# A change to a kernel

A Trainium2 kernel in raw Bass. Each change is traced through the code before it is run; then its result is given, and at the end why.

## The inputs

From the reference program:

~~~python
D_MODEL = 1024
BATCH = 1
SEQ = 128
DEPTH = 1
DEC_BATCH = 1
DEC_SEQ = 512
PAST_LEN = 128
GRID_W = 64
EPS = 1e-6
HY_CH = 512
HY_SHORT = 3
HY_EMB = 33
HY_FILT_HID = 64
HY_MIN_DECAY = math.log(1e-2) / 1.5
HY_MAX_DECAY = math.log(1e-2) / 0.3
GLA_HEADS = 4
GLA_DK = 64
GLA_DV = 128
GLA_KEY = GLA_HEADS * GLA_DK
GLA_VAL = GLA_HEADS * GLA_DV
GLA_RANK = 16
GLA_GATE_NORM = 16.0
GLA_CHUNK = 64
MIX_W = HY_CH + GLA_VAL
IN_COLS = 3 * HY_CH + 2 * GLA_KEY + 2 * GLA_VAL + 2 * GLA_RANK
PEER_HEADS = 8
PEER_NKEYS = 128
PEER_EXPERTS = PEER_NKEYS * PEER_NKEYS
PEER_DQ = 256
PEER_TOPK = 16
PEER_BLOCK = 128
kernel_name = "hyena_gla_peer_diffusion_step"
~~~

The reference program's inputs, by name, type and shape:

~~~text
x_prompt: float32 [1, 128, 1024]
x_sample: float32 [1, 512, 1024]
state_gla: float32 [1, 1, 2, 4, 64, 128]
c: float32 [1, 1024]
c_ctx: float32 [1024]
w_ada: float32 [1, 1024, 6144]
b_ada: float32 [1, 6144]
norm_pre1: float32 [1, 1024]
norm_post1: float32 [1, 1024]
norm_pre2: float32 [1, 1024]
norm_post2: float32 [1, 1024]
w_in: float32 [1, 1024, 3104]
hy_conv_w: float32 [1, 3, 1536]
hy_conv_b: float32 [1, 1536]
hf_w1: float32 [1, 33, 64]
hf_b1: float32 [1, 64]
hf_w2: float32 [1, 64, 64]
hf_b2: float32 [1, 64]
hf_w3: float32 [1, 64, 1024]
hf_freq: float32 [1, 64]
hy_bias: float32 [1, 512]
gla_w2_f: float32 [1, 16, 256]
gla_b_f: float32 [1, 256]
gla_w2_b: float32 [1, 16, 256]
gla_b_b: float32 [1, 256]
gla_norm: float32 [1, 128]
w_out: float32 [1, 1024, 1024]
peer_wq: float32 [1, 1024, 2048]
peer_keys: float32 [1, 8, 2, 128, 128]
peer_u: float32 [1, 16384, 1024]
peer_v: float32 [1, 16384, 1024]
~~~

## The kernel

This version passes the check below. Parts that the changes do not touch are left out, as marked.

~~~python
import math
from contextlib import ExitStack
import numpy as np
import concourse.bass as bass
from concourse import mybir
ALU = mybir.AluOpType
ACT = mybir.ActivationFunctionType
AX_X = mybir.AxisListType.X
F32 = mybir.dt.float32
F32R = mybir.dt.float32r
U32 = mybir.dt.uint32
U16 = mybir.dt.uint16
BF16 = mybir.dt.bfloat16
P = 128
# ... lines 15 to 19 left out
NT = T // P
# ... lines 21 to 31 left out
W_V, W_OG, W_QK, W_LR = 2048, 2560, 1536, 3072
# ... lines 33 to 49 left out
ADA_1, ADA_2 = 4, 10
# ... lines 51 to 69 left out
MIX_ORDER = [("mix", 0), ("mix", 1), ("mix", 2), ("turn", 0), ("mix", 3), ("turn", 1), ("mix", 4), ("turn", 2),
             ("turn", 3), ("ada", 10), ("turn", 4), ("ada", 11)]
# ... lines 72 to 76 left out
def bass_hybrid_layer(nc, x, cvec, w_ada, w_in, w_out, w_q, cols, hfcols, hf_w1, hf_w2, hf_w3,
# ... lines 78 to 83 left out
    with ctx:
        base = 16 * KiB + 256
        def at(name, kib, shape, dt=F32):
            return nc.alloc_sbuf_tensor_at(name, shape, dt, offset=int(base + kib * KiB))
# ... lines 88 to 166 left out
        x1b = at("x1b", 60, [P, NT, D])
        yout = at("yout", 80, [P, NT, D])
        place = [203 * KiB]
        def small(name, shape, dt=F32):
            n = int(np.prod(shape[1:])) * 4
            t = nc.alloc_sbuf_tensor_at(name, shape, dt, offset=base + place[0])
            place[0] += (n + 31) // 32 * 32
            return t
        ident = small("ident", [P, 128])
        iota = small("iota", [P, 128])
        colv = small("colv", [P, C_ALL])
        mod = small("mod", [P, 6 * KD, 2])
        scale1 = small("scale1", [P, KD, 2])
        scale2 = small("scale2", [P, KD, 2])
        gcol = small("gcol", [P, 2, KD, 2])
        cs = small("cs", [P, KD, CG])
        pick = small("pick", [P, 2])
        cin = small("cin", [P, KD, 2])
        stat = small("stat", [P, 4, 24])
        er = small("er", [P, 4, NT])
        ones_m = small("ones_m", [P, 128])
        assert base + place[0] <= 229344, place
        w_lr = at("w_lr", 70, [P, KD, LRM])
        tabp = at("tabp", 199, [P, 4, 128])
        hbend = at("hbend", 201, [P, 4, NT])
        mask = at("mask", 201.25, [P, 2, 128])
        hfc = at("hfc", 202.25, [HID, 3])
        fw1 = at("fw1", 197, [EMB, HID])
        fw2 = at("fw2", 197.5, [HID, HID])
        modrow = at("modrow", 36, [P, 2, 512])
        zf = at("zf", 60, [EMB, T])
        ft = at("ft", 64, [HID, 2, T])
        gw2 = at("gw2", 183, [LRM, 256])
        gnrow = at("gnrow", 202.5, [P, 128])
        st_out = at("st_out", 36, [P, 2, 2, 128])
        sval = at("sval", 196, [P, NT, HP, 16])
        sidx = at("sidx", 33, [P, NT, HP, 16], U16)
        selw = at("selw", 188, [P, NT, 3, HK])
        work = at("work", 140, [P, 10, HK])
        itopf = at("itopf", 145, [P, HP, 16])
        ps = ctx.enter_context(nc.psum_tensor("ps", [P, 8, 512], F32))
        order = ["fa_p", "fa_s", "ada0", "fb_p", "fb_s", "ada1", "adc0", "ada2"]
        order += [f"fc{t}{d}" for t in range(NT) for d in "fb"]
        order += ["adc1", "ada3", "adc2", "adc3"]
        order += [f"kd{f}{d}" for f in range(KD_1) for d in "cs"]
        order += ["tr1_p0", "tr1_p1"] + [f"tr1_{k}" for k in range(KD)]
        order += [f"kd{f}{d}" for f in range(KD_1, NT) for d in "cs"]
        order += [f"hy{c}{s}" for c in range(3 * CT) for s in "ps"]
        order += [f"v{t}" for t in range(NT)]
        order += [f"zt{t}" for t in range(NT)]
        order += [f"zd{f}{d}" for f in range(NT) for d in "cs"]
        order += ["lrp", "lrs"]
# ... lines 219 to 232 stand in the diff
        for kind, t in MIX_ORDER:
            order += {"mix": [f"mx0{t}", f"mx1{t}"], "turn": [f"tr2_{t}0", f"tr2_{t}1"], "ada": [f"ada{t}"]}[kind]
        order += ["adc10", "adc11", "hr0", "hr1"]
        for h in range(HP):
            order += [f"q{h}p", f"q{h}s"]
            if h == 0:
                order += [f"gr1{s}{h_}" for s in range(2) for h_ in range(2)]
            else:
                order += [f"sc{h-1}p", f"sc{h-1}s"]
        order += [f"sc{HP-1}p", f"sc{HP-1}s"]
        unit = {u: n for n, u in enumerate(order)}
        assert len(unit) == len(order)
        bank_full = sem("bank_full")
        drained = [sem(f"drained{b}") for b in range(8)]
        def bank(u, a=0, b=512):
            return ps[:, unit[u] % 8, a:b]
        def wait_bank_free(eng, u):
            if unit[u] >= 8:
                eng.wait_ge(drained[unit[u] % 8], unit[u] // 8)
        def wait_unit(eng, u):
            eng.wait_ge(bank_full, unit[u] + 1)
        def drain_of(u):
            return drained[unit[u] % 8]
        def wait_drained(eng, u):
            eng.wait_ge(drained[unit[u] % 8], unit[u] // 8 + 1)
        ld_small = sem("ld_small")
        ld_filt = sem("ld_filt")
        ld_dec = sem("ld_dec")
        ld_x = sem("ld_x")
        ld_tab = sem("ld_tab")
        ld_tabi = sem("ld_tabi")
# ... lines 264 to 285 left out
        ln_done = sem("ln_done")
        hb_ready = sem("hb_ready")
        bc_ready = sem("bc_ready")
        er_ready = sem("er_ready")
        exp_done = sem("exp_done")
        qe_ready = sem("qe_ready")
        am_ready = sem("am_ready")
        am_used = sem("am_used")
        sp_ready = sem("sp_ready")
        spd_zero = sem("spd_zero")
        st_out_ready = sem("st_out_ready")
        o_ssq = sem("o_ssq")
        o_ms = sem("o_ms")
        o_rt = sem("o_rt")
        o_ready = sem("o_ready")
        gate_ready = sem("gate_ready")
        diag_ready = sem("diag_ready")
        mix_ssq = sem("mix_ssq")
        mix_ms = sem("mix_ms")
        mix_rt = sem("mix_rt")
        x1_ready = sem("x1_ready")
        x1_ssq = sem("x1_ssq")
        x1_ms = sem("x1_ms")
        x1_rt = sem("x1_rt")
        xn2_ready = sem("xn2_ready")
        h2_ready = sem("h2_ready")
        h2hi_ready = sem("h2hi_ready")
        h2lo_ready = sem("h2lo_ready")
        qwhi_ready = sem("qwhi_ready")
        qwlo_ready = sem("qwlo_ready")
        st_done = sem("st_done")
        seq_dve = sem("seq_dve")
# ... lines 318 to 324 stand in the diff
        def last_unit(l):
            kind, i = l
            if kind == "ada":
                return f"ada{i}"
            if kind == "out":
                return f"mx{i // 512}{NT - 1}"
            if kind == "q":
                return f"q{i // P + 3}s"
            return {0: "hy3s", 512: "hy7s", 1024: "hy11s", W_V: f"v{NT - 1}", W_OG: f"og{NT - 1}", W_QK: "qk3s"}[i]
        def wtile(l):
            return wring[:, wslot[l] % 3]
        def wait_w(eng, l):
            eng.wait_ge(w_landed[wslot[l] % 3], 16 * (wslot[l] // 3 + 1))
        scols = slice(LP, T)
        def seq_cols(s):
            return (0, LP) if s == "p" else (LP, T)
        x1_stored = sem("x1_stored")
        ld_x1 = sem("ld_x1")
        idx_ready = sem("idx_ready")
        u_gathered = [sem(f"u_gathered{b}") for b in range(GSLOT)]
        v_gathered = [sem(f"v_gathered{b}") for b in range(GSLOT)]
        dot_done = sem("dot_done")
        cur_ready = sem("cur_ready")
        dots_gelu = sem("dots_gelu")
        w0_ready = sem("w0_ready")
        y0_zero = sem("y0_zero")
        v_added = sem("v_added")
        s2_used = sem("s2_used")
        y_tile = sem("y_tile")
        g_stored = [sem(f"g_stored{b}") for b in range(2)]
        a_stored = [sem(f"a_stored{b}") for b in range(4)]
        u_landed = [sem(f"u_landed{b}") for b in range(4)]
# ... lines 357 to 383 left out
        stored = sem("stored")
        assert len(loads) % 3 == 0
# ... lines 386 to 395 left out
        def _(sp_):
# ... lines 397 to 406 left out
            def load_w(l):
                kind, i = l
                n = wslot[l]
                if n >= 3:
                    wait_unit(sp_, last_unit(loads[n - 3]))
                src, c0 = {"ada": (w_ada, 512 * i), "in": (w_in, i), "out": (w_out, i), "q": (w_q, i)}[kind]
                sp_.dma_start(wtile(l), src.rearrange("(k p) n -> p k n", p=P)[:, :, c0:c0 + 512]
                              ).then_inc(w_landed[n % 3], 16)
            for l in loads[0:3]:
# ... lines 416 to 420 left out
            for l in loads[3:5]:
# ... lines 422 to 430 left out
            for l in loads[5:11]:
# ... lines 432 to 438 left out
            for l in loads[11:wslot["ada", NADA - 1]]:
# ... lines 440 to 444 left out
            small_load(out_state.rearrange("o r (k h) d e -> (o h d) r k e", h=2), st_out[:], stored)
            for l in loads[wslot["ada", NADA - 1]:-1]:
# ... lines 447 to 449 left out
            load_w(loads[-1])
# ... lines 451 to 457 left out
            wait_unit(sp_, last_unit(loads[-3]))
# ... lines 459 to 473 left out
            def step_b(it, first):
                for b in range(NB_B):
# ... lines 476 to 482 left out
                    elif b == HALF:
                        store_g(it * 2, 0, 1)
                    elif b % HALF == HALF - 1:
# ... lines 486 to 522 left out
            for n, t in enumerate([0] + list(range(1, NT))):
                sp_.wait_ge(y_fin, n + 1)
                sp_.dma_start(out[t * P:(t + 1) * P, :], yout[:, t]).then_inc(stored, 16)
            sp_.wait_ge(stored, 16 * (NT + 1))
        @block.tensor
        def _(pe):
# ... lines 529 to 545 left out
            def ada(i):
                u = f"ada{i}"
                wait_w(pe, ("ada", i))
                wait_bank_free(pe, u)
                for k in range(KD):
                    g = k % 4
                    last = pe.matmul(bank(u)[CG * g:CG * (g + 1)], cs[:, k, :], wtile(("ada", i))[:, k, :],
                                     start=(k < 4), stop=(k >= KD - 4))
                last.then_inc(bank_full, 1)
            def ada_cols(i):
                u = f"adc{i}"
                pe.wait_ge(modrow_ready, i + 1)
                wait_bank_free(pe, u)
                for c in range(4):
                    last = pe.matmul(bank(u, 2 * c, 2 * c + 2), modrow[:, i % 2, c * P:(c + 1) * P], pick[:], start=True, stop=True)
                last.then_inc(bank_full, 1)
# ... lines 562 to 564 left out
            ada(0)
            pe.wait_ge(f_sin, 1)
            both("fb_p", "fb_s", HID, [(fw2[:], fh[:, 0, 0:LP], fh[:, 0, LP:T])])
            ada(1)
            pe.wait_ge(ld_small, 16 * 3)
            pe.wait_ge(const_ready, 3)
            ada_cols(0)
            ada(2)
# ... lines 573 to 578 left out
                              ).then_inc(bank_full, 1)
            ada_cols(1)
            ada(3)
            ada_cols(2)
            ada_cols(3)
            def spectrum(name, a_c, a_s, f0=0, f1=NT):
                for f in range(f0, f1):
                    for j, (d, a) in enumerate((("c", a_c), ("s", a_s))):
                        u = f"{name}{f}{d}"
                        wait_bank_free(pe, u)
                        if f == 0:
                            last = pe.matmul(bank(u), tabp[:, j], a(0), start=True, stop=True)
                        else:
                            for t in range(4):
                                last = pe.matmul(bank(u), tab[:, t, j, (f - 1) * P:f * P], a(1 + t),
                                                 start=(t == 0), stop=(t == 3))
                        last.then_inc(bank_full, 1)
            pe.wait_ge(ld_tab, 32)
            pe.wait_ge(kpm_ready, NT)
            spectrum("kd", lambda t: kp[:, t], lambda t: km[:, t], 0, KD_1)
            pe.wait_ge(ld_small, 16 * 3)
            pe.wait_ge(xn_ready, NT)
            for h in range(2):
                transposes(f"tr1_p{h}", [x_sb[:, 0, (4 * h + j) * P:(4 * h + j + 1) * P] for j in range(4)])
            for k in range(KD):
                transposes(f"tr1_{k}", [x_sb[:, t, k * P:(k + 1) * P] for t in range(1, NT)])
            spectrum("kd", lambda t: kp[:, t], lambda t: km[:, t], KD_1, NT)
            for k in range(KD):
                wait_drained(pe, f"tr1_{k}")
            for c in range(3 * CT):
                l = ("in", 512 * (c // 4))
                if c % 4 == 0:
# ... lines 611 to 619 stand in the diff
                        last = pe.matmul(bank(u), hT[:, k, rows(t)], wtile(l)[:, k, :], start=(k == 0), stop=(k == KD - 1))
                    last.then_inc(bank_full, 1)
            by_token("v", ("in", W_V))
            pe.wait_ge(z_ready, CT)
            for t in range(NT):
                transposes(f"zt{t}", [z[:, c, rows(t)] for c in range(CT)])
            for t in range(NT):
                wait_drained(pe, f"zt{t}")
            spectrum("zd", lambda t: zt[:, t], lambda t: zt[:, t])
            pe.wait_ge(ld_lr, 16 * 5)
            both("lrp", "lrs", LRM, [(w_lr[:, k, :], hT[:, k, 0:LP], hT[:, k, LP:T]) for k in range(KD)])
            pe.wait_ge(y_ready, NT)
            pe.wait_ge(ld_tabi, 16)
            for c in range(CT):
                cc = slice(c * P, (c + 1) * P)
                up, us = f"yi{c}p", f"yi{c}s"
                wait_bank_free(pe, up)
                pe.matmul(bank(up, 0, LP), Yc[:, 0, cc], tabp[:, 2], start=True, stop=False)
                pe.matmul(bank(up, 0, LP), Yn[:, 0, cc], tabp[:, 3], start=False, stop=True).then_inc(bank_full, 1)
                wait_bank_free(pe, us)
                for f in range(4):
                    pe.matmul(bank(us), Yc[:, 1 + f, cc], tab[:, f, 0, :], start=(f == 0), stop=False)
                    last = pe.matmul(bank(us), Yn[:, 1 + f, cc], tab[:, f, 1, :], start=False, stop=(f == 3))
                last.then_inc(bank_full, 1)
            wait_w(pe, ("in", W_QK))
            for c in range(4):
                both(f"qk{c}p", f"qk{c}s", P,
                     [(wtile(("in", W_QK))[:, k, c * P:(c + 1) * P], hT[:, k, 0:LP], hT[:, k, LP:T]) for k in range(KD)])
            pe.wait_ge(ld_gw, 32)
            for u in ("lrp", "lrs"):
                wait_drained(pe, u)
# ... lines 651 to 662 stand in the diff
            for c in range(NT):
                wait_drained(pe, f"kT{c}")
            for t in range(NT):
                wait_drained(pe, f"v{t}")
            for c, d in KV_ORDER:
                u = f"kv{c}{d}"
                wait_bank_free(pe, u)
                for kt in range(2):
                    last = pe.matmul(bank(u, kt * 256, kt * 256 + 256), keT[:, c, "fb".index(d) * 2 + kt, :],
                                     v_sb[:, c, kt * 256:kt * 256 + 256], start=True, stop=True)
                last.then_inc(bank_full, 1)
            def chunk_out(c):
                u = f"o{c}"
                pe.wait_ge(am_ready, c + 1)
                if c == 0:
                    pe.wait_ge(sp_ready, 1)
                wait_bank_free(pe, u)
                for kt in range(2):
                    pair = bank(u, 256 * kt, 256 * kt + 256)
                    if c:
                        for j in range(2):
                            pe.matmul(pair, eq[:, 2 * j + kt, rows(c)], spd[:, j, c - 1, kt].rearrange("p x e -> p (x e)"),
                                      start=(j == 0), stop=False, skip_group_check=True)
                    for h in (2 * kt, 2 * kt + 1):
                        hc = slice(h * P, (h + 1) * P)
                        last = pe.matmul(bank(u, h * P, (h + 1) * P), am[:, c % 2, 0, hc], v_sb[:, c, hc],
                                         start=(c == 0), stop=True, skip_group_check=True)
                last.then_inc(bank_full, 1)
            for c in range(NT):
                for x in range(2):
                    u = f"at{c}{x}"
                    r = slice(64 * x, 64 * x + 64)
                    wait_bank_free(pe, u)
                    for q in range(4):
# ... lines 697 to 702 stand in the diff
            def gate_rows(g):
                for n in range(4):
                    u = f"gr{g}{n // 2}{n % 2}"
                    pe.wait_ge(diag_ready, 4 * g + n + 1)
                    wait_bank_free(pe, u)
                    pe.matmul(bank(u), ones_m[:], diag[:, n % 2], start=True, stop=True).then_inc(bank_full, 1)
            gate_rows(0)
            for c in range(NT):
                pe.wait_ge(o_ready, c + 1)
                transposes(f"ot{c}", [o_sb[:, c, h * P:(h + 1) * P] for h in range(HEADS)])
            pe.wait_ge(hy_done, 2 * CT)
            for c in range(NT):
                wait_drained(pe, f"ot{c}")
            for h in range(2):
                wait_w(pe, ("out", 512 * h))
            for kind, t in MIX_ORDER:
                if kind == "mix":
                    for h in range(2):
                        u = f"mx{h}{t}"
                        wait_bank_free(pe, u)
                        for k in range(KD):
                            last = pe.matmul(bank(u), mixT[:, k, rows(t)], wtile(("out", 512 * h))[:, k, :],
                                             start=(k == 0), stop=(k == KD - 1))
                        last.then_inc(bank_full, 1)
                elif kind == "ada":
                    ada(t)
                else:
                    pe.wait_ge(xn2_ready, t + 1)
                    for h in range(2):
                        transposes(f"tr2_{t}{h}", [mix_sb[:, t, (4 * h + j) * P:(4 * h + j + 1) * P] for j in range(4)])
            for i in range(ADA_2, NADA):
                ada_cols(i)
# ... lines 735 to 768 left out
            for b in range(8):
                pe.wait_ge(drained[b], len([u for u in order if unit[u] % 8 == b]))
# ... lines 771 to 847 left out
        def _(dve):
# ... lines 849 to 880 left out
            def modulation(i):
                u = f"adc{i}"
                wait_unit(dve, u)
                seq_pair = bank(u, 0, 8).rearrange("p (c s) -> p c s", s=2)
                dve.tensor_tensor(mod[:, 4 * i:4 * i + 4, :], seq_pair,
                                  colv[:, C_BADA + 4 * i:C_BADA + 4 * i + 4].unsqueeze(2).broadcast_to([P, 4, 2]),
                                  ALU.add).then_inc(drain_of(u), 1)
                wait_drained(dve, u)
            dve.wait_ge(ld_small, 16 * 3)
            modulation(0)
# ... lines 891 to 906 left out
            for i in range(1, ADA_1):
                modulation(i)
# ... lines 909 to 954 left out
                seq(dve.tensor_tensor(Yc[:, f], ytmp[:, 0], ytmp[:, 1], ALU.subtract))
                dve.tensor_tensor(ytmp[:, 0], bank(uc), Kcs[:, f, 1], ALU.mult).then_inc(drain_of(uc), 1)
                dve.tensor_tensor(ytmp[:, 1], bank(us), Kcs[:, f, 0], ALU.mult).then_inc(drain_of(us), 1)
                wait_drained(dve, uc)
                wait_drained(dve, us)
                dve.tensor_tensor(Yn[:, f], ytmp[:, 0], ytmp[:, 1], ALU.add).then_inc(y_ready, 1)
                dve.wait_ge(y_ready, f + 1)
            n = 0
            for c in range(CT):
                for s in "ps":
                    u = f"yi{c}{s}"
                    c0, c1 = seq_cols(s)
                    wait_unit(dve, u)
                    dve.scalar_tensor_tensor(ytmp[:, n % 2, 0:c1 - c0], z[:, c, c0:c1], colv[:, C_HB + c:C_HB + c + 1],
                                             bank(u, 0, c1 - c0), ALU.mult, ALU.add).then_inc(drain_of(u), 1)
                    wait_drained(dve, u)
                    dve.tensor_tensor(mixT[:, c, c0:c1], ytmp[:, n % 2, 0:c1 - c0], x0[:, c, c0:c1],
                                      ALU.mult).then_inc(hy_done, 1)
                    n += 1
                    dve.wait_ge(hy_done, n)
            for j in range(4):
                for s in "ps":
                    u = f"la{j}{s}"
                    c0, c1 = seq_cols(s)
                    wait_unit(dve, u)
                    b = colv[:, C_GB + j:C_GB + j + 1]
                    dve.tensor_scalar(eq[:, j, c0:c1], bank(u, 0, c1 - c0), b, None, ALU.add)
                    dve.tensor_scalar(la[:, j, c0:c1], bank(u, 0, c1 - c0), b, 0.0, ALU.add, ALU.min
                                      ).then_inc(drain_of(u), 1)
            for s in "ps":
                wait_drained(dve, f"la3{s}")
# ... lines 986 to 993 stand in the diff
                    src, dst = la[:, j, c * P:(c + 1) * P], bc[:, j, c * P:(c + 1) * P]
                    if j >= 2:
                        src, dst = src[:, ::-1], dst[:, ::-1]
                    last = dve.tensor_tensor_scan(dst, ones_b, src, 0.0, ALU.mult, ALU.add)
            seq(last)
            bc4 = bc[:, :, :].rearrange("p j (c t) -> p j c t", t=P)
            seq(dve.tensor_scalar(hbend[:, 0:2], bc4[:, 0:2, :, P - 1], 0.5, None, ALU.mult))
            dve.tensor_scalar(hbend[:, 2:4], bc4[:, 2:4, :, 0], 0.5, None, ALU.mult).then_inc(hb_ready, 1)
            dve.wait_ge(hb_ready, 1)
            for j in range(4):
                last = dve.tensor_tensor(bc4[:, j], bc4[:, j], hbend[:, j].unsqueeze(2).broadcast_to([P, NT, P]), ALU.subtract)
            last.then_inc(bc_ready, 1)
            modulation(5)
            dve.wait_ge(exp_done, 1)
            for c in range(4):
                for s in "ps":
                    wait_drained(dve, f"qk{c}{s}")
            for j in range(2):
                dve.tensor_tensor(ek[:, 2 * j:2 * j + 2], ek[:, 2 * j:2 * j + 2], qk[:, 2:4], ALU.mult)
# ... lines 1013 to 1020 stand in the diff
            dve.wait_ge(spd_zero, 1)
            def before_chunk(j, c):
                for h in range(2):
                    r = slice(64 * h, 64 * h + 64)
                    last = dve.tensor_tensor(spd[r, j, c - 1, :, h], s_cur[r, j], er_of(r, j, c), ALU.mult)
                return last
            for c, d in KV_ORDER:
                u = f"kv{c}{d}"
                j = "fb".index(d)
                if c:
                    seq(before_chunk(j, c))
                wait_unit(dve, u)
                for h in range(2):
                    r = slice(64 * h, 64 * h + 64)
                    kv = bank(u)[r].rearrange("p (k x e) -> p k x e", k=2, x=2)[:, :, h, :]
                    if c:
                        last = dve.tensor_tensor(s_cur[r, j], kv, spd[r, j, c - 1, :, h], ALU.add)
                    else:
                        last = dve.tensor_tensor(st_out[r, j], kv, er_of(r, j, 0), ALU.mult)
                last.then_inc(drain_of(u), 1)
                wait_drained(dve, u)
                if c:
                    seq(dve.tensor_tensor(s_cur[:, j], s_cur[:, j], er_of(slice(0, P), j, c), ALU.mult))
                else:
                    dve.sem_inc(st_out_ready, 1)
            before_chunk(0, NT - 1)
            before_chunk(1, 1).then_inc(sp_ready, 1)
            for c in range(NT):
                if c >= 2:
                    wait_unit(dve, f"o{c - 2}")
                for x in range(2):
                    u = f"at{c}{x}"
                    wait_unit(dve, u)
                    for j in range(2):
                        last = dve.tensor_tensor(am[:, c % 2, j].rearrange("p (k x t) -> p k x t", x=2, t=P)[:, :, x],
                                                 bank(u, 256 * j, 256 * j + 256).rearrange("p (k t) -> p k t", t=P),
                                                 mask[:, j].unsqueeze(1).broadcast_to([P, 2, P]), ALU.mult)
                    last.then_inc(drain_of(u), 1)
                wait_drained(dve, f"at{c}0")
# ... lines 1060 to 1065 stand in the diff
            rsqrt_mean(1, NT * HEADS, DV, o_ms, o_rt)
            dve.wait_ge(gate_ready, NT)
            for c in range(NT):
                seq(dve.tensor_tensor(o_sb[:, c].rearrange("p (h e) -> p h e", e=DV), o_sb[:, c].rearrange("p (h e) -> p h e", e=DV),
                                      stat[:, 1, 4 * c:4 * c + 4].unsqueeze(2).broadcast_to([P, HEADS, DV]), ALU.mult))
                dve.tensor_tensor(o_sb[:, c], o_sb[:, c], og_sb[:, c], ALU.mult).then_inc(o_ready, 1)
            modulated(scale2, 4 * KD, C_PRE2)
            def gate_diagonals(g):
                c, w = ((2 * KD, C_POST1), (5 * KD, C_POST2))[g]
                seq(dve.tensor_tensor(gcol[:, g], mod[:, c:c + KD, :],
                                      colv[:, w:w + KD].unsqueeze(2).broadcast_to([P, KD, 2]), ALU.mult))
                for n in range(4):
                    s, h = n // 2, n % 2
                    if n >= 2:
                        wait_unit(dve, f"gr{g}{(n - 2) // 2}{n % 2}")
                    elif g:
                        wait_unit(dve, f"gr01{n}")
                    dve.tensor_tensor(diag[:, n % 2].rearrange("p (k n) -> p k n", n=P),
                                      ident[:].unsqueeze(1).broadcast_to([P, 4, P]),
                                      gcol[:, g, 4 * h:4 * h + 4, s].unsqueeze(2).broadcast_to([P, 4, P]),
                                      ALU.mult).then_inc(diag_ready, 1)
            def wait_gate_rows(g):
                for n in range(4):
                    wait_drained(dve, f"gr{g}{n // 2}{n % 2}")
            gate_diagonals(0)
            dve.wait_ge(ld_xr, 16)
            wait_gate_rows(0)
            def rsqrt_of(v, ms, rt, n):
                dve.tensor_scalar(v, v, 1.0 / D, EPS, ALU.mult, ALU.add).then_inc(ms, 1)
                dve.wait_ge(rt, n)
                seq(dve.reciprocal(v, v))
            def mixed(t):
# ... lines 1098 to 1117 left out
            for kind, t in MIX_ORDER:
                if kind != "ada":
                    (mixed if kind == "mix" else turned)(t)
            for i in range(ADA_2, NADA):
                modulation(i)
# ... lines 1123 to 1133 left out
            def best_experts(t):
# ... lines 1135 to 1142 left out
                seq(last)
                for h in range(PH):
                    c_ = cand[:, h]
                    b0, b1 = best[:, 16 * h:16 * h + 8], best[:, 16 * h + 8:16 * h + 16]
                    seq(dve.max(b0, c_))
                    seq(dve.match_replace(crep[:], b0, c_, NEG))
                    dve.max_index(pos[:, 16 * h:16 * h + 8], b0, c_)
                    seq(dve.max(b1, crep[:]))
                    seq(dve.max_index(pos[:, 16 * h + 8:16 * h + 16], b1, crep[:]))
                bv = best.rearrange("p (h k) -> p h k", k=TOPK)
                seq(dve.tensor_tensor(selw[:, t, 2].rearrange("p (h k) -> p h k", k=TOPK), bv,
                                      bv[:, :, 0:1].broadcast_to([P, PH, TOPK]), ALU.subtract))
                sh = [work[:, 2 + j].bitcast(U32) for j in range(4)]
                ra, rb, tmp = work[:, 6], work[:, 7], work[:, 8]
                for j in range(4):
                    last = dve.tensor_scalar(sh[j], pos, 4 - j, None, ALU.logical_shift_right)
                seq(last)
                seq(dve.scalar_tensor_tensor(ra, sh[1], -2.0, sh[0], ALU.add, ALU.max))
                seq(dve.scalar_tensor_tensor(ra, sh[2], -8.0, ra, ALU.add, ALU.max))
                seq(dve.scalar_tensor_tensor(ra, sh[3], -24.0, ra, ALU.add, ALU.max))
                seq(dve.tensor_scalar(rb, ra, 8.0, 16.0, ALU.mult, ALU.add))
                seq(dve.scalar_tensor_tensor(rb, ra, 16.0, rb, ALU.mult, ALU.min))
                for m, c in ((4.0, 32.0), (2.0, 48.0)):
                    seq(dve.tensor_scalar(tmp, ra, m, c, ALU.mult, ALU.add))
                    seq(dve.tensor_tensor(rb, rb, tmp, ALU.min))
                seq(dve.tensor_tensor(rb, pos, rb, ALU.subtract))
                i4 = itopf[:].rearrange("p (h w) k -> p h w k", w=2)
                for j, rank in enumerate((ra, rb)):
                    seq(dve.tensor_tensor(oneh[:], rank.unsqueeze(2).broadcast_to([P, HK, 16]),
                                          iota[:, 0:16].unsqueeze(1).broadcast_to([P, HK, 16]), ALU.is_equal))
                    o4 = oneh[:].rearrange("p (h k) a -> p h k a", k=TOPK)
                    seq(dve.tensor_tensor(o4, o4, i4[:, :, j, :].unsqueeze(2).broadcast_to([P, PH, TOPK, 16]), ALU.mult))
                    seq(dve.tensor_reduce(selw[:, t, j], oneh[:], AX_X, ALU.add))
            dve.wait_ge(h2lo_ready, NT)
            for h in range(HP):
                up, us = f"sc{h}p", f"sc{h}s"
                wait_unit(dve, up)
                dve.tensor_copy(scores[:, 0, h], bank(up, 0, NKEYS)).then_inc(drain_of(up), 1)
                wait_unit(dve, us)
                dve.tensor_copy(scores[:, 1:NT, h], bank(us).rearrange("p (t n) -> p t n", n=NKEYS)).then_inc(drain_of(us), 1)
                wait_drained(dve, up)
                wait_drained(dve, us)
                for t in range(T_EARLY):
                    best_keys(t, h)
            wait_gate_rows(1)
            best_experts(0)
            seq(dve.scalar_tensor_tensor(work[:, 9], selw[:, 0, 0], float(NKEYS), selw[:, 0, 1], ALU.mult, ALU.add))
            dve.tensor_copy(idx0[:], work[:, 9]).then_inc(idx_ready, 1)
            for t in range(T_EARLY, NT):
                for h in range(HP):
                    best_keys(t, h)
            for t in range(1, NT):
                best_experts(t)
            dve.sem_inc(topk_exp_in, 1)
            dve.wait_ge(topk_exp, 1)
            for t in range(NT):
                ev = selw[:, t, 2].rearrange("p (h k) -> p h k", k=TOPK)
                seq(dve.tensor_reduce(work[:, 2, 0:PH], ev, AX_X, ALU.add))
                seq(dve.reciprocal(work[:, 2, 0:PH], work[:, 2, 0:PH]))
                norm = work[:, 2, 0:PH].unsqueeze(2).broadcast_to([P, PH, TOPK])
                if t == 0:
                    seq(dve.tensor_tensor(gate0[:].rearrange("p (h k) -> p h k", k=TOPK), ev, norm, ALU.mult))
                else:
                    dve.tensor_tensor(ev, ev, norm, ALU.mult).then_inc(sel_ready, 1)
                    dve.wait_ge(sel_ready, t)
            for d in range(NTD):
                dd = slice(d * P, (d + 1) * P)
                dve.wait_ge(cl_full, d + 1)
# ... lines 1211 to 1302 left out
        def _(act):
# ... lines 1304 to 1311 left out
            def mod_row(i):
                if i >= 2:
                    wait_unit(act, f"adc{i - 2}")
                move(f"ada{i}", modrow[:, i % 2])
                wait_drained(act, f"ada{i}")
                act.sem_inc(modrow_ready, 1)
# ... lines 1318 to 1320 left out
            for layer in range(2):
                act.wait_ge(f_arg, layer + 1)
                act.activation(fh[:, layer], ft[:, 0], ACT.Sin).then_inc(f_sin, 1)
                mod_row(layer)
            mod_row(2)
            act.wait_ge(ld_x, 16)
            for t in range(NT):
                if t:
                    act.wait_ge(ssq1, t)
                act.activation(Kscr[:], x_sb[:, t], ACT.Square,
                               accum_out=stat[:, 0, t:t + 1]).then_inc(ssq1, 1)
            act.wait_ge(ms1, 1)
            act.activation(stat[:, 0, 0:NT], stat[:, 0, 0:NT], ACT.Sqrt).then_inc(rt1, 1)
            for i in range(3, ADA_1):
                mod_row(i)
            for f in range(NT):
                for j, d in enumerate("cs"):
                    move(f"kd{f}{d}", Kcs[:, f, j])
            for c in range(3 * CT):
                dst = (x0, x1, z)[c // CT]
                for s in "ps":
                    u = f"hy{c}{s}"
                    c0, c1 = seq_cols(s)
                    wait_unit(act, u)
                    act.activation(dst[:, c % CT, c0:c1], bank(u, 0, c1 - c0), ACT.Identity,
                                   bias=colv[:, C_CB + c:C_CB + c + 1],
                                   scale=colv[:, C_CW + 3 * CT + c:C_CW + 3 * CT + c + 1]).then_inc(hyc1, 1)
            for t in range(NT):
                move(f"v{t}", v_sb[:, t])
            for t in range(NT):
                move(f"zt{t}", zt[:, t])
            act.wait_ge(y_ready, NT)
            for s in "ps":
                c0, c1 = seq_cols(s)
                u = f"lr{s}"
                move(u, lr_sb[:, c0:c1], bank(u, 0, c1 - c0)[0:LRM])
            act.wait_ge(hy_done, 2 * CT)
            for c in range(4):
                for s in "ps":
# ... lines 1360 to 1381 stand in the diff
                    act.activation(osq[:, h], bank(f"o{c}", h * DV, (h + 1) * DV), ACT.Square,
                                   accum_out=stat[:, 1, 4 * c + h:4 * c + h + 1]).then_inc(o_ssq, 1)
                    act.wait_ge(o_ssq, 4 * c + h + 1)
                move(f"o{c}", o_sb[:, c])
            act.wait_ge(o_ms, 1)
            act.activation(stat[:, 1, 0:NT * HEADS], stat[:, 1, 0:NT * HEADS], ACT.Sqrt).then_inc(o_rt, 1)
            def gate_rows(g):
                for n in range(4):
                    s, h = n // 2, n % 2
                    move(f"gr{g}{s}{h}", (g1row, g2row)[g][:, s, h * 512:(h + 1) * 512])
            gate_rows(0)
            for c in range(NT):
                move(f"ot{c}", mixT[:, CT:KD, c * P:(c + 1) * P], bank(f"ot{c}").rearrange("p (h t) -> p h t", t=P))
            def mixed(t):
                for h in range(2):
                    u = f"mx{h}{t}"
                    wait_unit(act, u)
                    seq(act.activation(sq_scr[:, 0:512], bank(u), ACT.Square, accum_out=stat[:, 2, 8 + 2 * t + h:9 + 2 * t + h]))
                    act.activation(mix_sb[:, t, h * 512:(h + 1) * 512], bank(u), ACT.Copy).then_inc(drain_of(u), 1)
                    wait_drained(act, u)
                act.sem_inc(mix_ssq, 1)
                act.wait_ge(mix_ms, t + 1)
                act.activation(stat[:, 2, t:t + 1], stat[:, 2, t:t + 1], ACT.Sqrt).then_inc(mix_rt, 1)
                act.wait_ge(x1_ready, t + 1)
                act.activation(sq_scr[:], x_sb[:, t], ACT.Square, accum_out=stat[:, 3, t:t + 1]).then_inc(x1_ssq, 1)
                act.wait_ge(x1_ms, t + 1)
                act.activation(stat[:, 3, t:t + 1], stat[:, 3, t:t + 1], ACT.Sqrt).then_inc(x1_rt, 1)
            def turned(t):
                for h in range(2):
                    wait_drained(act, f"tr2_{t}{h}")
                act.activation(h2hi[:, :, t * P:(t + 1) * P], h2T[:, :, t * P:(t + 1) * P], ACT.Copy).then_inc(h2hi_ready, 1)
            for kind, t in MIX_ORDER:
                if kind == "ada":
                    if t == ADA_2:
                        act.wait_ge(stored, 16)
                    mod_row(t)
                else:
                    (mixed if kind == "mix" else turned)(t)
            for h in range(2):
                move(f"hr{h}", h2row[:, h * 512:(h + 1) * 512])
            def split_q(h):
                l = ("q", 512 * (h // 4))
                if h % 4 == 0:
                    wait_w(act, l)
                if h >= 2:
                    wait_unit(act, f"q{h - 2}s")
                act.activation(qwhi[:, h % 2], wtile(l)[:, :, (h % 4) * P:(h % 4 + 1) * P], ACT.Copy).then_inc(qwhi_ready, 1)
            act.wait_ge(h2lo_ready, NT)
            split_q(0)
            for h in range(HP):
                if h + 1 < HP:
                    split_q(h + 1)
                if h >= 2:
                    wait_unit(act, f"sc{h - 2}s")
                for a, s in enumerate("ps"):
                    u = f"q{h}{s}"
                    move(u, qbuf[:, h % 2, a * TH:(a + 1) * TH], bank(u, 0, TH))
                if h == 0:
                    gate_rows(1)
            def split_u(n, b, first):
                act.wait_ge(u_landed[b % 4], n_round(n, b))
                if not (first and b < 2):
                    act.wait_ge(h_full, n - 1)
                    act.wait_ge(ulo_ready, n - 1)
                act.activation(uhi[:, b % 2], uraw[:, b % 4], ACT.Copy).then_inc(uhi_ready, 1)
            def n_round(n, b):
                return (n - b % 4) * 4 + 16
            def gelu(n, b, first):
                act.wait_ge(h_full, n + 1)
# ... lines 1451 to 1526 left out
        def _(pool):
# ... lines 1528 to 1531 left out
            for t in range(NT):
                wait_drained(pool, f"og{t}")
# ... lines 1534 to 1632 left out
    data = {
        "x": np.concatenate([a["x_prompt"][0], a["x_sample"][0]]),
        "cvec": np.stack([columns(a["c_ctx"]), columns(a["c"][0])], 2),
        "w_ada": a["w_ada"][0], "w_in": a["w_in"][0], "w_out": a["w_out"][0], "w_q": a["peer_wq"][0],
        "cols": np.concatenate(cols, 1),
        "hfcols": np.stack([a["hf_b1"][0], a["hf_b2"][0], a["hf_freq"][0]], 1),
# ... lines 1639 to 1662 left out
~~~

## The check

Each version is built for the chip and then run in the instruction-level simulator with its race detector on. The run must end, and the outputs must be finite and agree with the reference within bounds. A version can fail by a data race, a semaphore race, a deadlock, NaN or inf, wrong values, a read of memory that it has not written, or a refusal by the build. The simulator fills memory that was never written with NaN and refuses most reads of bytes that still belong to an earlier tile. The race detector takes semaphore waits and drains, with what follows from them, as order. Queue order serves between TensorE's matmuls and transposes, except in the row-tile case below; on another engine it does not order a compute instruction's write after an earlier compute instruction's read, whatever the distance. It also counts as data races, when nothing orders them, two engines on one PSUM bank and 32-partition quadrant, reads included; two matmuls from different row tiles of one tiling mode into one bank and quadrant; and two Pool instructions in which different Q7 cores both read or both write the same 16 partitions, the cores being counted from each operand's start partition. A wait on an engine's compute instruction covers its earlier compute instructions. Most reads of SBUF or PSUM bytes last written under another tensor's name are refused, padding included.

## Change 1, to the kernel above

~~~diff
--- before.py
+++ after.py
@@ -219,14 +219,12 @@
         order += [f"yi{c}{s}" for c in range(CT) for s in "ps"]
         order += [f"qk{c}{s}" for c in range(4) for s in "ps"]
         order += [f"la{j}{s}" for j in range(4) for s in "ps"]
-        for i in range(ADA_1, ADA_2):
-            order += [f"ada{i}"] + ([f"adc{i - 1}"] if i > ADA_1 else [])
-        order += [f"adc{ADA_2 - 1}"]
-        order += [f"og{t}" for t in range(NT)]
+        order += ["ada4", "ada5", "og0", "og1", "adc4", "adc5", "ada6", "ada7", "og2", "og3", "og4", "adc6", "adc7"]
         order += [f"kT{c}" for c in range(NT)]
         order += [f"kv{c}{d}" for c, d in KV_ORDER]
         for c in range(NT):
-            order += [f"at{c}0", f"at{c}1"] + ([f"o{c - 1}"] if c else [])
+            order += [f"at{c}0", f"at{c}1"] + {0: ["ada8"], 1: ["ada9"], 2: ["adc8"], 3: ["adc9"]}.get(c, [])
+            order += [f"o{c - 1}"] if c else []
         order += [f"o{NT - 1}"]
         order += [f"gr0{s}{h}" for s in range(2) for h in range(2)]
         order += [f"ot{c}" for c in range(NT)]
@@ -318,7 +316,7 @@
         seq_act = sem("seq_act")
         loads = []
         loads += [("ada", i) for i in range(ADA_1)] + [("in", 0), ("in", 512), ("in", 1024), ("in", W_V), ("in", W_QK)]
-        loads += [("ada", i) for i in range(ADA_1, ADA_2)] + [("in", W_OG), ("out", 0), ("out", 512)]
+        loads += [("ada", 4), ("ada", 5), ("in", W_OG)] + [("ada", i) for i in range(6, ADA_2)] + [("out", 0), ("out", 512)]
         loads += [("ada", i) for i in range(ADA_2, NADA)]
         loads += [("q", 512 * i) for i in range(4)]
         wslot = {l: n for n, l in enumerate(loads)}
@@ -611,9 +609,9 @@
                     wait_w(pe, l)
                 both(f"hy{c}p", f"hy{c}s", P,
                      [(wtile(l)[:, k, (c % 4) * P:(c % 4 + 1) * P], hT[:, k, 0:LP], hT[:, k, LP:T]) for k in range(KD)])
-            def by_token(name, l):
+            def by_token(name, l, tiles=range(NT)):
                 wait_w(pe, l)
-                for t in range(NT):
+                for t in tiles:
                     u = f"{name}{t}"
                     wait_bank_free(pe, u)
                     for k in range(KD):
@@ -651,12 +649,16 @@
             for j in range(4):
                 r = slice(LRB * (j // 2), LRB * (j // 2) + RANK)
                 both(f"la{j}p", f"la{j}s", P, [(gw2[r, (j % 2) * P:(j % 2 + 1) * P], lr_sb[r, 0:LP], lr_sb[r, LP:T])])
-            for i in range(ADA_1, ADA_2):
-                ada(i)
-                if i > ADA_1:
-                    ada_cols(i - 1)
-            ada_cols(ADA_2 - 1)
-            by_token("og", ("in", W_OG))
+            ada(4)
+            ada(5)
+            by_token("og", ("in", W_OG), range(2))
+            ada_cols(4)
+            ada_cols(5)
+            ada(6)
+            ada(7)
+            by_token("og", ("in", W_OG), range(2, NT))
+            ada_cols(6)
+            ada_cols(7)
             pe.wait_ge(qe_ready, 1)
             for c in range(NT):
                 transposes(f"kT{c}", [ek[:, j, rows(c)] for j in range(4)])
@@ -697,6 +699,10 @@
                         last = pe.matmul(bank(u, q * P, (q + 1) * P), ek[r, q, rows(c)], eq[r, q, rows(c)],
                                          start=True, stop=True)
                     last.then_inc(bank_full, 1)
+                if c < 2:
+                    ada(8 + c)
+                elif c < 4:
+                    ada_cols(6 + c)
                 if c:
                     chunk_out(c - 1)
             chunk_out(NT - 1)
@@ -986,8 +992,7 @@
             dve.scalar_tensor_tensor(eq[:], la[:], -2.0, eq[:], ALU.mult, ALU.add).then_inc(ax_ready, 1)
             dve.wait_ge(ln_done, 1)
             seq(dve.tensor_tensor(la[:], la[:], eq[:], ALU.subtract))
-            for i in range(4, 5):
-                modulation(i)
+            modulation(4)
             ones_b = ones_m[:, 0:P]
             for j in range(4):
                 for c in range(NT):
@@ -1013,8 +1018,8 @@
             for j in range(2):
                 last = dve.tensor_tensor(eq[:, 2 * j:2 * j + 2], eq[:, 2 * j:2 * j + 2], qk[:, 0:2], ALU.mult)
             last.then_inc(qe_ready, 1)
-            for i in range(6, ADA_2):
-                modulation(i)
+            modulation(6)
+            modulation(7)
             dve.wait_ge(ld_state, 16)
             def er_of(r, j, c):
                 return er[r, 2 * j:2 * j + 2, c].unsqueeze(2).broadcast_to([r.stop - r.start, 2, P])
@@ -1060,6 +1065,8 @@
                 wait_drained(dve, f"at{c}1")
                 dve.tensor_tensor(am[:, c % 2, 0], am[:, c % 2, 0], am[:, c % 2, 1], ALU.add).then_inc(am_ready, 1)
                 dve.wait_ge(am_ready, c + 1)
+                if c >= 3:
+                    modulation(5 + c)
             for c in range(NT):
                 wait_drained(dve, f"o{c}")
             dve.wait_ge(o_ssq, NT * HEADS)
@@ -1360,22 +1367,25 @@
                     c0, c1 = seq_cols(s)
                     u = f"qk{c}{s}"
                     move(u, qk[:, c, c0:c1], bank(u, 0, c1 - c0), scale=DK ** -0.5 if c < 2 else 1.0)
+            mod_row(4)
+            mod_row(5)
             act.wait_ge(ax_ready, 1)
             seq(act.activation(eq[:], eq[:], ACT.Exp, scale=-1.0))
             act.activation(eq[:], eq[:], ACT.Ln, bias=1.0).then_inc(ln_done, 1)
-            for i in range(4, 7):
-                mod_row(i)
             act.wait_ge(hb_ready, 1)
             act.activation(er[:], hbend[:], ACT.Exp, scale=1 / GATE_NORM).then_inc(er_ready, 1)
             act.wait_ge(bc_ready, 1)
             act.activation(ek[:], bc[:], ACT.Exp, scale=-1 / GATE_NORM)
             act.activation(eq[:], bc[:], ACT.Exp, scale=1 / GATE_NORM).then_inc(exp_done, 1)
-            for i in range(7, ADA_2):
-                mod_row(i)
             for t in range(NT):
                 move(f"og{t}", og_sb[:, t], func=ACT.Silu)
+                if t == 1:
+                    mod_row(6)
+                    mod_row(7)
             for c in range(NT):
                 move(f"kT{c}", keT[:, c].rearrange("p j n -> p (j n)"))
+            mod_row(8)
+            mod_row(9)
             for c in range(NT):
                 wait_unit(act, f"o{c}")
                 for h in range(HEADS):
~~~

### Trace

1. Hunks, in the diff's order.
 - `order`: ada4..ada9, adc4..adc9 and og0..og4 are interleaved anew. ada8, ada9, adc8 and adc9 move among the `at`/`o` units.
 - `loads`: `("in", W_OG)` moves to index 11, and ada6..9 take indices 12..15.
 - `by_token`: gains a `tiles` argument.
 - PE: the ada/og sequence is rewritten, and `ada(8 + c)` and `ada_cols(6 + c)` are placed in the `at` loop.
 - DVE: `modulation(4)` is written out. `modulation(6)` and `modulation(7)` stay after `qe_ready`. `modulation(5 + c)` comes for c = 3, 4 in the mask loop.
 - ACT: `mod_row(4)` and `(5)` go before `ax_ready`, `(6)` and `(7)` after og1, and `(8)` and `(9)` after the kT moves.
 Touched: the PSUM banks, `drained`, `bank_full`, `modrow_ready`, `modrow` and the `wring` slots.

2. Does the PE issue order match `order`? Count la0p as 0. la takes 0..7, then ada4 8, ada5 9, og0 10, og1 11, adc4 12, adc5 13, ada6 14, ada7 15, og2..4 16..18, adc6 19, adc7 20, kT 21..25, kv 26..35. Then at00 36, at01 37, ada8 38, at10 39, at11 40, ada9 41, o0 42, at20 43, at21 44, adc8 45, o1 46, at30 47, at31 48, adc9 49, o2 50, at40 51, at41 52, o3 53, o4 54. PE issues `ada(8)`, `ada(9)` at c=0,1 and `ada_cols(8)`, `ada_cols(9)` at c=2,3, each before `chunk_out(c - 1)`. The two agree, so `bank_full` counts name the right units.

3. Can the first part deadlock? og4 (18) needs og0 (10) drained by ACT, whose og0 move comes after `bc_ready`. DVE reaches `bc_ready` through `modulation(4)`, which needs adc4 (12), already issued before og4. adc4 needs `modrow_ready` 5, given by `mod_row(4)` ahead of `ax_ready`. For their banks, ada6 and ada7 (14, 15) need only la3 drained. adc6 (19) needs og1 (11) drained and `modrow_ready` 7, both given by ACT after `exp_done`. adc7 (20) needs adc4 drained, and kT0 (21) needs adc5 drained, which DVE does before its `exp_done` wait. No cycle.

4. Can the late part deadlock? ACT waits ada8 (38) and ada9 (41) before touching o0 (42), and both are issued earlier. o1 (46) needs ada8 drained, already passed by ACT. o2 (50) needs o0 drained by ACT, with no wait on a later unit. o3 (53) needs adc8 (45) drained: DVE runs `modulation(8)` at c=3, after `am_ready` 4, and waits only o1 (46) before that. gr0 at 57 needs adc9 (49) drained, done at DVE c=4. This closes too.

5. Weight slots: W_OG is load 11, slot 2. Load 14 (ada8) reuses slot 2 after `last_unit` = og4, and load 12 (ada6) reuses slot 0 after ada4. ada6 is consumed at 14, after `load_w` waited only ada4's unit. ada7 (13, slot 1) waits ada5. ada8 and ada9 (14, 15) wait og4 and ada7. out0 (16) waits ada7, out512 (17) waits ada8, ada10 (18) waits ada9. W_OG stays resident for og0..og4. Every load wait precedes its consumer, so this is consistent.

6. `modrow` halves among themselves: `mod_row(i)` waits `adc{i - 2}` by `wait_unit`. `mod_row(6)` waits adc4 (12), and `mod_row(8)` waits adc6 (19). Reads of the half are finished before it is overwritten.

7. `modrow` against other tensors: `modrow = at("modrow", 36, [P, 2, 512])` covers 4096 bytes, 36 to 40 KiB. `st_out = at("st_out", 36, [P, 2, 2, 128])` covers 2048 bytes, 36 to 38 KiB. Half `modrow[:, 0]` is also 2048 bytes at 36 KiB, so it is exactly `st_out`. Which even rows run around the life of `st_out`? In the old order ada4..ada9 ended before kT and kv, and the next row, ada10, is guarded by `if t == ADA_2: act.wait_ge(stored, 16)`. Now `mod_row(8)` writes `modrow[:, 0]` after the kT moves, once ada8 (38) is full.

8. Who writes `st_out`? DVE does, in the c=0 kv units (within 26..35), `dve.tensor_tensor(st_out[r, j], kv, er_of(r, j, 0), ALU.mult)`. SP reads it by `small_load(out_state..., st_out[:], stored)`. ada8 waits unit 30 drained and at00/at01 wait 28 and 29, so the DVE writes may be ordered before the ACT write, depending on `KV_ORDER`, which is left out. Is the SP read ordered before it? `mod_row(8)` waits adc6, ada8 and then its own drain. None of these follows the store's completion, and no `stored` wait stands before it.

9. Does the SP queue order the store ahead by position? The store stands after `for l in loads[11:wslot["ada", NADA - 1]]`, that is loads 11..18. Load 18 (ada10) waits `last_unit(loads[15])` = ada9, unit 41. So the store is issued only after ada9 is full, while ACT's overwrite is released by ada8 at 38. Lines 440 to 444 are left out, but an extra wait there cannot make ACT wait for the store.

10. Is the opposite order guaranteed, ACT write before DMA read? ada9 (41) waits bank 33, a kv unit drained by DVE, and nothing from ACT's ada8 move. Only o1 (46) needs that drain. So in the printed lines ACT's write and the DMA's read of 36 to 38 KiB are unordered. The Trainium skill's architecture page says engines run in parallel and synchronize only through semaphores, so different positions in different streams give nothing. If ACT wins, `out_state` would also carry ada8's row and the bytes would stand under another name.

11. `mod_row(9)` uses 38 to 40 KiB, outside `st_out`. PSUM: at{c}0 and at{c}1 remain in separate banks, and ada8 waits for its bank drained, so no collision is added.

12. Ranking: bank order, semaphores and weight slots hold. The shared bytes of `modrow[:, 0]` and `st_out` are unguarded on every schedule, because the `stored` wait now covers ada10 but not ada8. The forecast is a data race between ACT's ada8 copy and the state store; a refused read of renamed bytes is the next most likely report.

Verdict before the run: it fails with a data race (chance of passing: 4 in 100).

### Result

The version read memory that it had not written, or went out of bounds.

~~~text
RuntimeError: Attempt to read data for sbuf tensor st_out_153 (id: 110) accessed memory that's potentially conflicting with
  - modrow_148 (line 87, 
~~~

## Trying a fix

Steps 7 to 10 found this fault. The refused read is of `st_out_153` (id 110), likely by the state store; `modrow_148` (line 87, then the message is cut) is the conflicting name, which fits row 8. A repair must keep row 8 off half 0 until `stored`.

~~~diff
--- before.py
+++ after.py
@@ -330,4 +330,6 @@
                 return f"q{i // P + 3}s"
             return {0: "hy3s", 512: "hy7s", 1024: "hy11s", W_V: f"v{NT - 1}", W_OG: f"og{NT - 1}", W_QK: "qk3s"}[i]
+        def mod_half(i):
+            return 1 if i == ADA_2 - 2 else i % 2
         def wtile(l):
             return wring[:, wslot[l] % 3]
@@ -556,5 +558,5 @@
                 wait_bank_free(pe, u)
                 for c in range(4):
-                    last = pe.matmul(bank(u, 2 * c, 2 * c + 2), modrow[:, i % 2, c * P:(c + 1) * P], pick[:], start=True, stop=True)
+                    last = pe.matmul(bank(u, 2 * c, 2 * c + 2), modrow[:, mod_half(i), c * P:(c + 1) * P], pick[:], start=True, stop=True)
                 last.then_inc(bank_full, 1)
             pe.wait_ge(ld_filt, 16 * 5)
@@ -1319,6 +1321,7 @@
             def mod_row(i):
                 if i >= 2:
-                    wait_unit(act, f"adc{i - 2}")
-                move(f"ada{i}", modrow[:, i % 2])
+                    back = 1 if ADA_2 - 2 <= i < ADA_2 else 2
+                    wait_unit(act, f"adc{i - back}")
+                move(f"ada{i}", modrow[:, mod_half(i)])
                 wait_drained(act, f"ada{i}")
                 act.sem_inc(modrow_ready, 1)
@@ -1386,5 +1389,4 @@
                 move(f"kT{c}", keT[:, c].rearrange("p j n -> p (j n)"))
             mod_row(8)
-            mod_row(9)
             for c in range(NT):
                 wait_unit(act, f"o{c}")
@@ -1394,4 +1396,6 @@
                     act.wait_ge(o_ssq, 4 * c + h + 1)
                 move(f"o{c}", o_sb[:, c])
+                if c == 0:
+                    mod_row(9)
             act.wait_ge(o_ms, 1)
             act.activation(stat[:, 1, 0:NT * HEADS], stat[:, 1, 0:NT * HEADS], ACT.Sqrt).then_inc(o_rt, 1)
~~~

Half 0 now holds no row between row 6 and the guarded row 10, so `st_out` keeps its bytes. Rows 7, 8 and 9 share half 1, each waiting for the previous `adc`. The new risk is a cycle: `mod_row(9)` needs adc8 (45), whose bank needs at01 (37), while adc9 (49) needs ada9 drained; that closes. A left-out tensor over 38 to 40 KiB remains possible, though the change already wrote there. Chance of passing: 85 in 100.

The patched version passed the check.

The patched version passed, so half 1 works for row 8; it was not run on a chip. This cures the fault. It gives up the early copy of row 9, which now waits for adc8 and follows the o0 move. One wording needs correcting: "A repair must" names one way, since disjoint addresses would also serve. "The previous `adc`" is the last one to read half 1: adc5 for row 7, adc7 for row 8 and adc8 for row 9.

## Why change 1 failed

Tensors that share bytes need the last reader of one to finish before the other is written, and the Trainium skill's architecture page says engines synchronize only through semaphores. Before the change, rows ada4 to ada9 were copied ahead of the kT moves, and `act.wait_ge(stored, 16)` held ada10.

A chip would be harmed (not run): nothing holds the copy of row 8 into `modrow[:, 0]` until the store has read `st_out`, so `out_state` could carry the ada8 row.

The trace in hindsight. Steps 7 to 10 found the right pair. Step 12 went wrong with "The forecast is a data race between ACT's ada8 copy and the state store; a refused read of renamed bytes is the next most likely report." It assumed that the pair was unordered, but among the left-out lines SP waits for all of `o_ready` before the store, and DVE raises `o_ready` after ACT's `o_ssq` increments, which follow the copy of row 8.

Step 9 already held that the store follows ada9 at 41, while ACT is released at 38. Between them PE still runs at10 and at11, and SP must then issue the ada10 load. With the `o_ready` wait the read comes after the overwrite in a proved order, so it is no race, and the check refuses a read of bytes last written under another name. Step 10 left the order open.

Step 4 says of DVE at c=3 that it "waits only o1 (46) before that". It also waits for at30 (47) and at31 (48). Both are issued before o2 and o3, so the deadlock finding stands.

Three smaller slips change nothing. Step 2 gives kv ten units (26..35), though `KV_ORDER` is left out. The DVE code calls `before_chunk(0, NT - 1)` and `before_chunk(1, 1)` after the loop, which most likely means eight units, without (4, f) and (1, b). Every number from at00 on would then be two lower, in the forecast of the try as well, and so would the kv units 28, 29, 30 and 33 that steps 8 and 10 name (step 10 calls 33 a bank); the order and these distances stay. Step 5 says that ada9 (load 15) waits ada7, but `loads[n - 3]` is load 12, ada6. Step 10 says of the drain of ada8 "Only o1 (46) needs that drain." In the failing version adc8 needs it too, through `modrow_ready`, but it also comes after ada9.

To carry over. When a copy into a shared scratch buffer is moved past the point where an overlapping tensor is written, check that a wait, or what follows from one, orders that tensor's last reader before the first later copy into the shared bytes, and find what delays that reader on its own queue. If a wait, or what follows from one, orders the read after the overwrite, expect this check to report a refused read under the other name rather than a race.
